# A change to a kernel

A Trainium2 kernel in raw Bass for eight cores. Each change is traced through the code before it is run; then its result is given, and at the end why.

## The inputs

From the reference program:

~~~python
D_MODEL = 1024
BATCH = 1
SEQ = 2048
DEPTH = 1
CHUNK = 64
D_MIX = D_MODEL
D_ATTN = D_MIX // 2
D_LRU = D_MIX - D_ATTN
N_ATTN_HEADS = 8
HEAD_DIM = D_ATTN // N_ATTN_HEADS
N_LRU_BLOCKS = 8
LRU_BLOCK = D_LRU // N_LRU_BLOCKS
LRU_CONV_W = 4
LRU_C = 8.0
LEFT_CHUNKS = 8
BAND = (LEFT_CHUNKS + 1) * CHUNK
MAX_REL = 128
N_REL = (CHUNK - 1) + MAX_REL + 1
D_FF = 2816
FFN_CONV_W = 3
D_IN = 3 * D_ATTN + 2 * D_LRU
ALPHA = (2 * DEPTH) ** 0.25
BETA = (8 * DEPTH) ** -0.25
LN_EPS = 1e-5
NEG_INF = -1e30
kernel_name = "hymba_rglru_chunkattn_convffn_deepnorm"
~~~

The reference program's inputs, by name, type and shape, before any split over the cores:

~~~text
x: float32 [1, 2048, 1024]
ln_in_g: float32 [1024]
ln_in_b: float32 [1024]
w_in: float32 [1, 1024, 2560]
b_in: float32 [1, 2560]
rel_bias: float32 [1, 8, 192]
lru_conv_w: float32 [1, 4, 512]
lru_conv_b: float32 [1, 512]
lru_w_a: float32 [1, 8, 64, 64]
lru_b_a: float32 [1, 512]
lru_w_x: float32 [1, 8, 64, 64]
lru_b_x: float32 [1, 512]
lru_lambda: float32 [1, 512]
w_out: float32 [1, 1024, 1024]
b_out: float32 [1, 1024]
ln1_g: float32 [1, 1024]
ln1_b: float32 [1, 1024]
ffn_w_up: float32 [1, 1024, 5632]
ffn_b_up: float32 [1, 5632]
ffn_conv_w: float32 [1, 3, 5632]
ffn_conv_b: float32 [1, 5632]
ffn_w_down: float32 [1, 2816, 1024]
ffn_b_down: float32 [1, 1024]
ln2_g: float32 [1, 1024]
ln2_b: float32 [1, 1024]
~~~

## The kernel

This version passes the check below. Parts that the changes do not touch are left out, as marked.

~~~python
from contextlib import ExitStack
import numpy as np
import concourse.bass as bass
from concourse import mybir
F32 = mybir.dt.float32
F32R = mybir.dt.float32r
ALU = mybir.AluOpType
ACT = mybir.ActivationFunctionType
AX = mybir.AxisListType
P = 128
CORES = 8
T, D = 2048, 1024
KD = D // P
OWN = T // CORES
HALO = 2
Q = OWN + HALO
DA = 512
NA = DA // P
HEADS, HD = 8, 64
CHUNK, LEFT, MAX_REL = 64, 8, 128
FF = 2816
NF = FF // P
EPS = 1e-5
ALPHA = 2.0 ** 0.25
SCALE = HD ** -0.5
NEG = -1e30
LRU_C = 8.0
CW, FW = 4, 3
NEAR = 2 * P
WIN = LEFT * CHUNK + P
KEYS = WIN + 2 * P
KT = KEYS // P
FIRST_KEY = T - KEYS
BLOCKS = [(0, 256, 0), (256, 384, 512), (640, 512, 0), (1152, 384, 512), (1536, 512, 0)]
NBLK = len(BLOCKS)
UNITS = NBLK * NA
OWN_AT = BLOCKS[-1][1] - Q
TILES = T // P
TILE_OF_BLOCK = [range(b0 // P, (b0 + n) // P) for b0, n, _ in BLOCKS]
HALO_TILE = TILES
SLOT = [4, 5, 1, 2, 3, 0, 6, 4, 5, 1, 2, 3, 4, 5, 0, 6]
COLS = {}
_at = 0
for _name, _n in (("g0", KD), ("b0", KD), ("b_in", 20), ("taps", CW * NA), ("conv_b", NA), ("b_a", NA),
                  ("b_x", NA), ("lam", NA), ("keep", CORES), ("far", HEADS), ("far_halo", 1)):
    COLS[_name] = _at
# ... lines 47 to 53 stand in the diff
JOB_FFN = 29
# ... lines 55 to 61 stand in the diff
    GROUPS += [(_kind, _c, 0), (_kind, _c, 1)] if _kind == "k" else [(_kind, _c, 0)]
    GROUP_END.append(len(GROUPS))
# ... lines 64 to 75 stand in the diff
ATT_STEPS = 2 * HEADS + 7
def window(u):
    return 0 if u == 0 else 1 + ATT[u][1]
def attend_at(u):
    h, half = divmod(u - 6, 2)
    return (h, half) if 0 <= h < HEADS else None
def out_at(u):
# ... lines 83 to 88 left out
R_LRU = R_WXL + 32768
R_Z = R_LRU + 36864
ZP = D + 8
R_RAW = R_Z + 7 * ZP * 4
R_RING = R_RAW + RAW_SLOTS * 4096
R_ROWS = R_RING + 16384
R_XL = R_ROWS + 8192
R_XH = R_XL + 4128
R_GW = R_XH + 4096
# ... lines 98 to 103 left out
    def at(self, offset, name, shape, dt=F32):
        return self.nc.alloc_sbuf_tensor_at(name, [P, *shape], dt, offset=self.base + offset)
# ... lines 106 to 109 left out
class Own:
    def __init__(self, eng, sem):
        self.eng, self.sem, self.n = eng, sem, 0
    def did(self, instruction):
        instruction.then_inc(self.sem, 1)
        self.n += 1
    def wait(self):
        self.eng.wait_ge(self.sem, self.n)
def f32(x):
    return x.bitcast(F32)
# ... lines 120 to 123 left out
def program(nc, io, out):
    stack = ExitStack()
    sem = lambda name, n=None: (stack.enter_context(nc.semaphore(name)) if n is None else
                                [stack.enter_context(nc.semaphore(f"{name}{i}")) for i in range(n)])
# ... lines 128 to 141 left out
    raw = m.at(R_RAW, "raw", [RAW_SLOTS, D])
# ... lines 143 to 145 left out
    gain0 = m.at(R_ROWS, "gain0", [D])
    shift0 = m.at(R_ROWS + 4096, "shift0", [D])
    xl = m.at(R_XL, "xl", [2, CW - 1 + 512])
    halo = m.at(R_XH, "halo", [D])
    gw_hi = m.at(R_GW, "gw_hi", [NA, 2, P], F32R)
    gw_lo = m.at(R_GW + 4096, "gw_lo", [NA, 2, P], F32R)
    keys2 = m.at(R_WXL, "keys2", [HEADS, KEYS], F32R)
    mask = m.at(R_WXL + HEADS * KEYS * 4, "mask", [KEYS], F32R)
# ... lines 154 to 162 stand in the diff
    HB, QZ = 32, 3 * P
    qz_hi = m.at(R_GW, "qz_hi", [QZ], F32R)
    qz_lo = m.at(R_GW + QZ * 4, "qz_lo", [QZ], F32R)
    near_halo = m.at(R_GW + 3072, "near_halo", [NEAR])
    HQ = HEADS * HALO
    hp_hi = m.at(R_GW + 4096, "halo_probs_hi", [5, HQ], F32R)
    hp_lo = m.at(R_GW + 4096 + 320, "halo_probs_lo", [5, HQ], F32R)
# ... lines 170 to 199 left out
    mask_sel = m.little("mask_sel", [3, P], F32R)
# ... lines 201 to 203 left out
    carry = m.little("carry", [NA])
    stats = m.little("stats", [3, 12])
    mean_var = m.little("mean_var", [3, 2])
    z_shift = m.little("z_shift", [3, 1])
    conv0 = m.little("conv_bias", [NA])
    var_eps = m.little("var_eps", [3, 1])
    rstd = m.little("rstd", [3, 1])
# ... lines 211 to 213 left out
    def col(name, i=0):
        return cols[:, COLS[name] + i:COLS[name] + i + 1]
    def z_slot(t):
        return halo[:, :] if t == HALO_TILE else z[:, SLOT[t], 0:D]
    def x_slot(t):
        return 7 if t == HALO_TILE else SLOT[t]
    def rows(t):
        return HALO if t == HALO_TILE else P
    def rows_of(half):
        return slice(HD * half, HD * half + HD)
    def cols_of(at, name, i):
        return cols[at, COLS[name] + i:COLS[name] + i + 1]
    def halo_at(h):
        return slice(HB * h + HQ - HALO, HB * h + HQ)
    def job_place(j):
# ... lines 229 to 237 left out
        if j in JOB_V:
            i = 2 * JOB_V.index(j)
            return flat3(wv_hi[:, i:i + 2, :]), flat3(wv_lo[:, i:i + 2, :])
        if j < JOB_FFN:
            return wo_hi[j - JOB_OUT][:, :], wo_lo[j - JOB_OUT][:, :]
        s = (j - JOB_FFN) % FFN_SLOTS
        return ffn_hi[s][:, :], ffn_lo[s][:, :]
    consts_in, ident_in, rows_in, b_out_in, near_in, near_a_in, near_c_in, valid_in, out_stored = map(sem, (
        "consts_in", "ident_in", "rows_in", "b_out_in", "near_in", "near_a_in", "near_c_in", "valid_in",
# ... lines 247 to 262 stand in the diff
        "attended", "out_hi", "out_lo", "y_lru_hi", "y_lru_lo"))
    (mixed, half_mixed, summed, var1, rstd1, h1_ready, h1_turned, h1_hi, h1_lo, up_done, up_in, up_ready, conv1_done,
     gelu_done, product_done, hid_hi_done, hid_lo_done, down_done, carried2, var2, rstd2, y_ready) = map(sem, (
        "mixed", "half_mixed", "summed", "var1", "rstd1", "h1_ready", "h1_turned", "h1_hi", "h1_lo", "up_done",
# ... lines 267 to 272 stand in the diff
        else:
            eng.wait_ge(w_lo_dve, sum(i not in POOL_JOBS for i in range(j + 1)))
    def wait_place(eng, j):
        if j in JOB_CHUNK:
            i = JOB_CHUNK.index(j)
            if i >= 2:
                eng.wait_ge(proj_done, GROUP_END[i - 2])
            if i == 1:
                eng.wait_ge(h_lo_done, NBLK * KD)
                eng.wait_ge(recur_ready, UNITS - 2)
        elif j in JOB_V:
            eng.wait_ge(y_lru_done, NA)
        elif JOB_OUT <= j < JOB_OUT + 4:
            eng.wait_ge(proj_done, len(GROUPS))
        elif JOB_OUT + 4 <= j < JOB_FFN:
            eng.wait_ge(scored, NU)
        elif j >= JOB_FFN:
            f = j - JOB_FFN
            if f < 3:
                eng.wait_ge(attended, HEADS)
# ... lines 293 to 307 left out
    def norm_tiles(s):
        b, c = divmod(s, NA)
        if b + 2 < NBLK:
            tiles = list(TILE_OF_BLOCK[b + 2])
            return (tiles[0:2], tiles[2:3], tiles[3:4], [])[c]
        return [HALO_TILE] if s == NA * (NBLK - 2) else []
# ... lines 314 to 320 left out
    NORM_ORDER = [t for b in range(2) for t in TILE_OF_BLOCK[b]] + [
        t for s in range(UNITS) for t in norm_tiles(s)]
    assert sorted(NORM_ORDER) == list(range(TILES + 1))
    N0 = len(TILE_OF_BLOCK[0])
# ... lines 325 to 331 left out
    def group_out(g):
        kind, c, part = GROUPS[g]
# ... lines 334 to 336 left out
    RES = [z_slot(14), z_slot(15), halo[:, :]]
    with stack, nc.Block() as block:
        @block.sync
        def _(sp):
            def load_x(t):
                slot = x_slot(t)
                src = io["x_halo"] if t == HALO_TILE else io["x"][bass.ts(t, P), :]
# ... lines 344 to 377 left out
            sp.dma_start(b_out[:, :], io["b_out"].partition_broadcast(P)).then_inc(b_out_in, 16)
            sp.dma_start(near_halo[0:HQ, :], io["near_halo"]).then_inc(near_in, 16)
# ... lines 380 to 382 left out
            sp.wait_ge(carried, 3)
# ... lines 384 to 386 left out
            sp.wait_ge(proj_done, len(GROUPS))
# ... lines 388 to 391 left out
            sp.dma_start(gain1[:, :], io["ln1_g"].partition_broadcast(P)).then_inc(rows_in, 16)
            sp.dma_start(shift1[:, :], io["ln1_b"].partition_broadcast(P)).then_inc(rows_in, 16)
# ... lines 394 to 396 left out
            for dst, name in ((b_down, "ffn_b_down"), (gain2, "ln2_g"), (shift2, "ln2_b")):
                sp.dma_start(dst[:, :], io[name].partition_broadcast(P)).then_inc(rows_in, 16)
            sp.dma_start(ffn_vec[:, :, :], io["ffn_vectors"]).then_inc(rows_in, 16)
            for j in range(JOB_FFN + 6, JOBS):
                load_job(j)
            for i in range(2):
                sp.wait_ge(y_ready, i + 1)
                sp.dma_start(out[bass.ts(i, P), :], RES[i]).then_inc(out_stored, 16)
            sp.wait_ge(out_stored, 32)
        @block.gpsimd
        def _(pool):
            own = Own(pool, own_pool)
            g = nc.gpsimd
            g.memset(minus_half[:, :], -0.5).then_inc(pool_const, 1)
            g.memset(tail[:, :, :], 0.0).then_inc(pool_const, 1)
            pool.wait_ge(pool_const, 2)
            def root_var(r, i):
                own.did(g.tensor_scalar(var_eps[0:r, i, :], mean_var[0:r, i, 1:2], EPS, None, ALU.add))
                own.wait()
                return g.tensor_tensor(out=rstd[0:r, i, :], in0=var_eps[0:r, i, :], in1=minus_half[0:r, :],
                                       op=ALU.pow)
# ... lines 418 to 432 stand in the diff
                g.tensor_tensor(out=lo, in0=raw[:, j % RAW_SLOTS, :], in1=f32(hi), op=ALU.subtract
                                ).then_inc(w_lo_pool, 1)
            def h_low(b, k):
                i = KD * b + k
                pool.wait_ge(h_part_done, i + 1)
                g.tensor_scalar(hT_lo[:, k, h_cols(b)], h_part[:, i % 2, 0:BLOCKS[b][1]], 1.0,
                                col("b0", k), ALU.mult, ALU.add).then_inc(h_lo_done, 1)
            def xl_head(s):
# ... lines 441 to 450 left out
                pool.wait_ge(xl_in, s + 1)
# ... lines 452 to 455 left out
                own.wait()
                g.tensor_copy(tail[:, c, :], xl[:, slot, n:n + CW - 1]).then_inc(xl_ready, 1)
                pool.wait_ge(xl_ready, s + 1)
            def xc_low(s):
                b, _ = divmod(s, NA)
                n = BLOCKS[b][1]
                pool.wait_ge(xc_hi_done, s + 1)
                g.tensor_tensor(out=xc_lo[:, s % 2, 0:n], in0=xc[s % 3][:, 0:n],
                                in1=f32(xc_hi[:, s % 2, 0:n]), op=ALU.subtract).then_inc(xc_lo_done, 1)
            def input_u(s):
# ... lines 466 to 468 left out
                g.tensor_tensor(out=state[:, c, 0:n], in0=state[:, c, 0:n], in1=inflow[:, c, 0:n],
                                op=ALU.mult).then_inc(u_done, 1)
# ... lines 471 to 473 left out
            done_norm = N0 + len(TILE_OF_BLOCK[1])
# ... lines 475 to 488 left out
                    input_u(i)
                xc_low(s)
                for i in now[1:]:
                    input_u(i)
            for stage, i in PROJECT:
                if stage == "u":
# ... lines 495 to 501 stand in the diff
                    own.wait()
                    for kind, at in enumerate((P, 2 * P, 0)):
# ... lines 504 to 524 stand in the diff
                    own.did(g.tensor_scalar(near[h], near[h], col("far", h), None, ALU.subtract))
                    own.wait()
                    step = g.memset(near[h][0:CHUNK, NEAR - CHUNK:NEAR], NEG)
                step.then_inc(near_ready, 1)
            pool.wait_ge(near_in, 32)
            g.tensor_scalar(near_halo[0:HQ, :], near_halo[0:HQ, :],
                            cols[0:HQ, COLS["far_halo"]:COLS["far_halo"] + 1], None, ALU.subtract
                            ).then_inc(near_ready, 1)
            tables((4, 5, 6), near_in, 32)
            tables((0, 1, 2, 3), near_a_in, 16)
            def norm_probs(u):
                r = HQ if u == 0 else P
                pool.wait_ge(recip_done, u + 1)
                g.tensor_scalar(probs[0:r, u % 3, :], probs[0:r, u % 3, :], inv_total[0:r, u % 3, :], 1.0,
                                ALU.mult, ALU.mult).then_inc(normed, 1)
            for u in range(ATT_STEPS + 1):
# ... lines 541 to 547 left out
                if 3 <= u <= 2 * HEADS + 1 and u % 2 == 1:
# ... lines 549 to 554 left out
                    g.tensor_copy(pT_hi[h % 2][:, 0:5, 0:HALO], hp_hi[:, :, cols_h]).then_inc(halo_copied, 1)
                    g.tensor_copy(pT_lo[h % 2][:, 0:5, 0:HALO], hp_lo[:, :, cols_h]).then_inc(halo_copied, 1)
            for i in range(3):
                pool.wait_ge(var1, i + 1)
                root_var(ROWS1[i][0], i).then_inc(rstd1, 1)
            def cut_up(t):
                for part in range(2):
                    pool.wait_ge(up_in, 2 * t + part + 1)
                    edge = up[:, part, t % 2, 0:HALO]
                    g.tensor_scalar(edge, edge, col("keep", CORES - 1), 1.0, ALU.mult, ALU.mult
# ... lines 565 to 572 stand in the diff
        @block.scalar
        def _(act):
            own = Own(act, own_act)
            def weights_hi(j):
# ... lines 577 to 583 stand in the diff
                if b >= 2:
                    act.wait_ge(xl_done, NA * (b - 1))
                nc.scalar.activation(hT_hi[:, k, h_cols(b)], turn_bank(i)[:, 0:BLOCKS[b][1]], ACT.Identity,
                                     scale=col("g0", k), bias=col("b0", k)).then_inc(h_hi_done, 1)
            def xl_evacuate(s):
                b, c = divmod(s, NA)
                n = BLOCKS[b][1]
                act.wait_ge(xl_done, s + 1)
                if s >= 2:
                    act.wait_ge(conv_done, s - 1)
                nc.scalar.activation(xl[:, s % 2, CW - 1:CW - 1 + n], bank(2 + s % 2)[:, 0:n], ACT.Identity,
                                     bias=col("b_in", 3 * NA + c)).then_inc(xl_in, 1)
# ... lines 596 to 598 left out
                nc.scalar.activation(xc[s % 3][:, 0:n], bank(2 + s % 2)[:, 0:n], ACT.Identity,
                                     scale=col("taps", NA * (CW - 1) + c), bias=conv0[:, c:c + 1]
                                     ).then_inc(xc_in, 1)
            def gates(s):
# ... lines 603 to 608 left out
                own.wait()
                if s == 0:
                    act.wait_ge(rates_ready, 2)
                if b > 0:
                    act.wait_ge(scan_done, NA * (b - 1) + c + 1)
                rt = lambda row: rate[:, row, c:c + 1]
                nc.scalar.activation(decay[:, c, 0:n], r, ACT.Exp, scale=rt(0), bias=rt(0))
                nc.scalar.activation(state[:, c, 0:n], r, ACT.Exp, scale=rt(1), bias=rt(1))
                nc.scalar.activation(r, r, ACT.Tanh, scale=rt(2), bias=rt(2)).then_inc(gate_act_done, 1)
            def root(b):
                n = BLOCKS[b][1]
# ... lines 620 to 633 stand in the diff
                for b, k in turn_blocks(s):
# ... lines 635 to 640 stand in the diff
                if s in FRONT_JOBS:
                    weights_hi(FRONT_JOBS[s])
            def project_high(gr):
                kind, c, part = GROUPS[gr]
                src = group_out(gr)
                act.wait_ge(proj_done, gr + 1)
                if kind == "k":
                    for half in range(2):
                        at = rows_of(half)
# ... lines 650 to 668 stand in the diff
                if stage == "gate":
                    gates(i)
                if stage == "root":
                    root(i)
                if stage == "y_lru":
                    act.wait_ge(valid_in, 16)
                    act.wait_ge(mask_done, 1)
# ... lines 676 to 684 stand in the diff
            act.wait_ge(proj_done, len(GROUPS))
            nc.scalar.activation(y_hi[:, NA:KD, :], gl[:, :, :], ACT.Copy).then_inc(y_lru_hi, 1)
            def exponent(u):
                r = HQ if u == 0 else P
                act.wait_ge(max_done, u + 1)
                if u >= 3:
                    act.wait_ge(probs_turned, u - 2)
                nc.scalar.activation(probs[0:r, u % 3, :], pair[u % 2][0:r, 0:WIN], ACT.Exp,
                                     bias=neg_max[0:r, u % 3, :], accum_out=total[0:r, u % 3, :]
                                     ).then_inc(exp_done, 1)
            def split_high(u):
                act.wait_ge(probs_turned, u + 1)
                if u == 0:
                    nc.scalar.activation(hp_hi[:, :, :], pair[2][:, 0:5 * HQ].rearrange("p (j q) -> p j q", j=5),
                                         ACT.Copy).then_inc(split_hi, 1)
# ... lines 700 to 706 left out
            for u in range(ATT_STEPS + 1):
# ... lines 708 to 711 left out
                if (h := out_at(u)) is not None:
                    rows_h = slice(HD * (h % 2), HD * (h % 2) + HD)
                    act.wait_ge(attended, h + 1)
                    nc.scalar.activation(y_hi[rows_h, h // 2, :], bank(6 + h % 2)[rows_h, 0:Q], ACT.Identity,
                                         bias=cols[rows_h, COLS["b_in"] + 2 * NA + h // 2:
                                                   COLS["b_in"] + 2 * NA + h // 2 + 1]).then_inc(out_hi, 1)
# ... lines 718 to 734 left out
            act.wait_ge(rows_in, 128)
            for t in range(NF):
                for part in range(2):
# ... lines 738 to 740 left out
                    nc.scalar.activation(up[:, part, t % 2, :], bank((2 * t + part) % 4)[:, 0:Q], ACT.Identity,
                                         bias=ffn_vec[:, FW + 1, t + part * NF:t + part * NF + 1]
# ... lines 743 to 746 left out
                gate = conv[:, 1, t % 2, :]
                nc.scalar.activation(gate, gate, ACT.Gelu_apprx_tanh).then_inc(gelu_done, 1)
                if t + 2 < NF:
                    weights_hi(JOB_FFN + 3 * (t + 2) + 2)
                hidden_high(t)
        @block.vector
        def _(dve):
            own = Own(dve, own_dve)
            v = nc.vector
            def weights_lo(j):
                hi, lo = job_place(j)
# ... lines 758 to 765 stand in the diff
                own.wait()
                v.bn_aggr(mean_var[0:r, i, :], stats[0:r, i, :]).then_inc(ready, 1)
            def layer_norm(a, r, i, gain, shift, ready, n, done):
                dve.wait_ge(ready[0], n)
                own.did(v.scalar_tensor_tensor(a, a, mean_var[0:r, i, 0:1], gain[0:r, :], ALU.subtract, ALU.mult))
                own.wait()
                dve.wait_ge(ready[1], n)
                v.scalar_tensor_tensor(a, a, rstd[0:r, i, :], shift[0:r, :], ALU.mult, ALU.add
                                       ).then_inc(done, 1)
            def stats_of(n):
# ... lines 776 to 779 left out
                if n >= 3:
                    dve.wait_ge(z_ready, n - 2)
                mean_and_var(z_slot(t)[0:rows(t), :], rows(t), n % 3, var_ready)
            def h_partial(b, k):
                i = KD * b + k
                dve.wait_ge(h_hi_done, i + 1)
                if i >= 2:
                    dve.wait_ge(h_lo_done, i - 1)
                n = BLOCKS[b][1]
                v.scalar_tensor_tensor(h_part[:, i % 2, 0:n], turn_bank(i)[:, 0:n], col("g0", k),
                                       f32(hT_hi[:, k, h_cols(b)]), ALU.mult, ALU.subtract
                                       ).then_inc(h_part_done, 1)
            def convolve(s):
                b, c = divmod(s, NA)
                n = BLOCKS[b][1]
                dst = xc[s % 3][:, 0:n]
                dve.wait_ge(xc_in, s + 1)
                dve.wait_ge(xl_ready, s + 1)
                for k in range(CW - 1):
                    if k:
                        own.wait()
                    step = v.scalar_tensor_tensor(dst, xl[:, s % 2, k:k + n], col("taps", NA * k + c), dst,
# ... lines 802 to 804 left out
                step.then_inc(conv_done, 1)
# ... lines 806 to 808 left out
                v.tensor_copy(xc_hi[:, s % 2, 0:n], dst).then_inc(xc_hi_done, 1)
# ... lines 810 to 819 left out
            def scan(s):
# ... lines 821 to 831 left out
                step = v.tensor_tensor_scan(h, decay[:, c, 0:n], h, before, ALU.mult, ALU.add)
                if b < NBLK - 1:
                    own.did(step)
                    own.wait()
                    step = v.tensor_copy(carry[:, c:c + 1], state[:, c, n - 1:n])
# ... lines 837 to 846 left out
                chain(v.tensor_scalar(cols[:, COLS["b_in"]:COLS["b_in"] + NA],
                                      cols[:, COLS["b_in"]:COLS["b_in"] + NA], SCALE, None, ALU.mult))
                half = cols[:, COLS["b_a"]:COLS["b_x"] + NA]
                v.tensor_scalar(half, half, 0.5, None, ALU.mult).then_inc(rates_ready, 1)
            def rates():
# ... lines 852 to 866 left out
                v.tensor_scalar(acc, acc, -LRU_C, None, ALU.mult).then_inc(rates_ready, 1)
            dve.wait_ge(consts_in, 16)
            lam = cols[:, COLS["lam"]:COLS["lam"] + NA]
            v.scalar_tensor_tensor(soft[:, 0, :], lam, -1.0, lam, ALU.mult, ALU.max).then_inc(soft_act, 1)
# ... lines 871 to 875 left out
            done_norm = N0 + len(TILE_OF_BLOCK[1])
# ... lines 877 to 886 left out
            for s in range(UNITS):
# ... lines 888 to 897 left out
                    gated(i)
                convolve(s)
                if s in FRONT_JOBS:
                    weights_lo(FRONT_JOBS[s])
            def project_low(gr):
                kind, c, part = GROUPS[gr]
# ... lines 904 to 912 stand in the diff
                    for half in range(2):
                        at, other, h = rows_of(half), rows_of(1 - half), 2 * c + half
                        step = v.scalar_tensor_tensor(keys2[other, h, cols_k], src[at, :],
                                                      cols_of(at, "b_in", NA + c), f32(keys2[at, h, cols_k]),
                                                      ALU.add, ALU.subtract)
                    step.then_inc(proj_lo, 1)
                if kind == "q":
                    dve.wait_ge(mask_done, 1)
# ... lines 921 to 931 stand in the diff
                                    ).then_inc(proj_lo, 1)
            for stage, i in PROJECT:
                if stage == "gate":
                    gated(i)
                if stage == "scan":
# ... lines 937 to 958 stand in the diff
            v.tensor_tensor(out=y_lo[:, NA:KD, :], in0=gl[:, :, :], in1=f32(y_hi[:, NA:KD, :]), op=ALU.subtract
                            ).then_inc(y_lru_lo, 1)
            def maximum(u):
                r = HQ if u == 0 else P
                sc = pair[u % 2][0:r, :]
                dve.wait_ge(scored, u + 1)
                if u == 0:
                    dve.wait_ge(near_ready, 1)
                    table = near_halo[0:HQ, :]
                else:
                    h, _ = ATT[u]
                    dve.wait_ge(near_ready, 4 if h == HEADS - 1 else 3)
# ... lines 971 to 973 left out
                own.wait()
                v.tensor_reduce(neg_max[0:r, u % 3, :], sc[:, 0:WIN], AX.X, ALU.max, negate=True
                                ).then_inc(max_done, 1)
            def invert_total(u):
                r = HQ if u == 0 else P
                dve.wait_ge(exp_done, u + 1)
                v.reciprocal(inv_total[0:r, u % 3, :], total[0:r, u % 3, :]).then_inc(recip_done, 1)
            def split_low(u):
                dve.wait_ge(split_hi, u + 1)
                if u == 0:
                    dst, hi = hp_lo[:, :, :], hp_hi[:, :, :]
                else:
                    h, i = ATT[u]
                    at = (slice(None), slice(1 + i, 6 + i), slice(HALO + P * i, HALO + P * (i + 1)))
                    dst, hi = pT_lo[h % 2][at], pT_hi[h % 2][at]
                n = 5 * HQ if u == 0 else WIN
                v.tensor_tensor(out=dst, in0=pair[2][:, 0:n].rearrange("p (j q) -> p j q", j=5), in1=f32(hi),
                                op=ALU.subtract).then_inc(split_lo, 1)
# ... lines 992 to 1012 left out
            def turn_low(i):
                r, c0, _ = ROWS1[i]
# ... lines 1015 to 1018 left out
            for i, (r, _, n) in enumerate(ROWS1):
                res = RES[i][0:r, :]
# ... lines 1021 to 1025 left out
                else:
# ... lines 1027 to 1033 left out
                    own.wait()
                    v.bn_aggr(mean_var[0:r, i, :], stats[0:r, i, :]).then_inc(var1, 1)
# ... lines 1036 to 1041 left out
            def convolve_up(t, part):
                vec = lambda row: ffn_vec[:, row, t + part * NF:t + part * NF + 1]
                src, dst = up[:, part, t % 2, :], conv[:, part, t % 2, :]
# ... lines 1045 to 1048 left out
                own.wait()
                own.did(v.scalar_tensor_tensor(dst, src[:, 1:1 + OWN], vec(1), dst, ALU.mult, ALU.add))
                own.wait()
                v.scalar_tensor_tensor(dst, src[:, 2:2 + OWN], vec(2), dst, ALU.mult, ALU.add
                                       ).then_inc(conv1_done, 1)
            dve.wait_ge(rows_in, 128)
            for t in range(NF):
# ... lines 1056 to 1059 left out
                gate = conv[:, 1, t % 2, :]
                dve.wait_ge(gelu_done, t + 1)
                v.tensor_tensor(out=gate, in0=gate, in1=conv[:, 0, t % 2, :], op=ALU.mult
                                ).then_inc(product_done, 1)
                if t == 1:
                    dve.wait_ge(h1_ready, 3)
                    for i in range(2):
                        v.scalar_tensor_tensor(RES[i], RES[i], ALPHA, b_down[:, :], ALU.mult, ALU.add
                                               ).then_inc(carried2, 1)
# ... lines 1069 to 1074 stand in the diff
                own.did(v.tensor_tensor(out=RES[i], in0=RES[i], in1=pair[2 + i][:, :], op=ALU.add))
                own.wait()
                mean_and_var(RES[i], P, i, var2)
                layer_norm(RES[i], P, i, gain2, shift2, (var2, rstd2), i + 1, y_ready)
        @block.tensor
        def _(pe):
            pe.wait_ge(ident_in, 16)
            def turn(b, k):
                i = KD * b + k
                pe.wait_ge(z_ready, TILE_OF_BLOCK[b][-1] + 1)
                if i >= 6:
                    before = i - 6 if i < KD else i - 2
                    pe.wait_ge(h_part_done, before + 1)
# ... lines 1088 to 1090 left out
                last.then_inc(turned, 1)
            def xl_product(s):
                b, c = divmod(s, NA)
                n = BLOCKS[b][1]
                if s >= 2:
                    pe.wait_ge(xc_in, s - 1)
                for k in range(KD):
                    if c == 0:
                        pe.wait_ge(h_lo_done, KD * b + k + 1)
# ... lines 1100 to 1104 left out
                last.then_inc(xl_done, 1)
# ... lines 1106 to 1128 left out
            def bank_free(gr):
                if gr < 2:
                    pe.wait_ge(h_part_done, NBLK * KD)
                elif gr < 4:
                    pe.wait_ge(xc_in, UNITS)
                elif GROUPS[gr - 4][0] == "g":
                    pe.wait_ge(proj_hi, gr - 3)
                else:
                    pe.wait_ge(proj_lo, SPLIT_GROUPS[gr - 3])
            for stage, i in PROJECT:
                if stage == "gate":
                    gates(i)
                if stage == "chunk":
                    wait_low(pe, JOB_CHUNK[i])
                    for gr in range(GROUP_END[i - 1] if i else 0, GROUP_END[i]):
                        kind, _, part = GROUPS[gr]
# ... lines 1145 to 1150 left out
                        last.then_inc(proj_done, 1)
                if stage == "value":
                    gr = V_GROUP + i
                    c0 = 512 + P * i if i < 3 else P * (i - 3)
                    bank_free(gr)
                    for k in range(KD):
                        if i == 0 and k % 2 == 0:
                            wait_low(pe, JOB_V[k // 2])
# ... lines 1159 to 1161 left out
                    last.then_inc(proj_done, 1)
            def scores(u):
                w = window(u)
                if u == 1:
                    pe.wait_ge(proj_lo, SPLIT_GROUPS[-1])
                if u >= 2:
                    pe.wait_ge(exp_done, u - 1)
                if u == 0:
                    kind = 2
                    terms = [(qz[:, (HB - HALO) * h + HQ - HALO:(HB - HALO) * h + HQ - HALO + P], h)
# ... lines 1172 to 1178 stand in the diff
                                     stop=False)
                for n, (q, h) in enumerate(terms):
                    for lo, hi in ((0, 512), (512, WIN)):
                        keys = slice(w * P + lo, w * P + hi)
                        last = nc.tensor.matmul(pair[u % 2][:, lo:hi], q, keys2[:, h, keys], start=False,
                                                stop=n == len(terms) - 1)
# ... lines 1185 to 1194 left out
            def attend(h, part):
# ... lines 1196 to 1199 left out
                seen = [(2, 0, Q), (3, 0, Q), (4, 0, Q), (1, 0, HALO + P), (0, 0, HALO), (5, HALO, Q),
                        (6, HALO + P, Q)]
                for n, (j, lo, hi) in list(enumerate(seen))[3 * part:3 + 4 * part]:
                    vs = (v_hi[:, j, bass.ts(h // 2, P)], v_lo[:, j, bass.ts(h // 2, P)])
                    last = three_passes(nc.tensor, bank(6 + h % 2)[:, lo:hi], *vs, pT_hi[h % 2][:, j, lo:hi],
                                        pT_lo[h % 2][:, j, lo:hi], n == 0, n == KT - 1)
                if part:
# ... lines 1207 to 1212 stand in the diff
                if (now := attend_at(u)) is not None:
                    attend(*now)
                if 0 <= u - TURN_LAG < NU:
                    turn_probs(u - TURN_LAG)
            def mix(i, halves=(0, 1)):
                _, c0, n = ROWS1[i]
# ... lines 1219 to 1221 left out
                for k in OUT_ORDER:
                    if i == 0:
                        wait_low(pe, JOB_OUT + k)
# ... lines 1225 to 1234 left out
            def turn_h1(i):
                r, _, _ = ROWS1[i]
# ... lines 1237 to 1250 left out
            def up_product(t, part):
# ... lines 1252 to 1255 left out
                wait_low(pe, JOB_FFN + f)
# ... lines 1257 to 1287 left out
def host_layout(inputs):
# ... lines 1289 to 1293 left out
    chunk = lambda w, c0: w[:, c0:c0 + P].reshape(KD, P, P).transpose(1, 0, 2).reshape(P, D)
# ... lines 1295 to 1318 left out
    at = lambda dist: np.clip(dist, -(CHUNK - 1), MAX_REL) + CHUNK - 1
# ... lines 1320 to 1327 left out
    cores = []
    for c in range(CORES):
        start = T - OWN * (c + 1)
        own = dict(shared)
# ... lines 1332 to 1344 left out
def kernel(**inputs):
# ... lines 1346 to 1348 left out
    cores = [{f"in_{name}": v for name, v in core.items()} for core in host_layout(inputs)]
    io = {name[3:]: nc.dram_tensor(name, v.shape, F32, kind="ExternalInput").ap()
# ... lines 1351 to 1355 left out
~~~

## The check

Each version is built for the chip and then run in the instruction-level simulator with its race detector on. The run must end, and the outputs must be finite and agree with the reference within bounds. A version can fail by a data race, a semaphore race, a deadlock, NaN or inf, wrong values, a read of memory that it has not written, or a refusal by the build. The simulator fills memory that was never written with NaN and refuses most reads of bytes that still belong to an earlier tile.

## Change 1, to the kernel above

~~~diff
--- before.py
+++ after.py
@@ -47,7 +47,8 @@
     _at += _n
 NCOLS = _at
 JOB_XL, JOB_GATES = 0, 4
-CHUNKS = [(kind, c) for kind in "kgq" for c in range(NA)]
+CHUNKS = [("k", 0), ("k", 1), ("g", 0), ("g", 1), ("k", 2), ("g", 2), ("g", 3), ("q", 0), ("q", 1), ("q", 2),
+          ("q", 3), ("k", 3)]
 JOB_CHUNK = list(range(5, 17))
 JOB_V = [17, 18, 19, 20]
 JOB_OUT = 21
@@ -55,7 +56,7 @@
 JOBS = JOB_FFN + 3 * NF
 RAW_SLOTS = 3
 FFN_SLOTS = 10
-POOL_JOBS = {JOB_V[1], JOB_V[3], JOB_OUT + 5, JOB_OUT + 7} | {JOB_FFN + 3 * t + 2 for t in range(2, NF)}
+POOL_JOBS = {JOB_V[1], JOB_V[3], JOB_OUT + 5, JOB_OUT + 7}
 GROUPS = []
 GROUP_END = []
 for _kind, _c in CHUNKS:
@@ -64,12 +65,18 @@
 V_GROUP = len(GROUPS)
 GROUPS += [("v", _j, 0) for _j in range(KT)]
 SPLIT_GROUPS = [sum(k != "g" for k, _, _ in GROUPS[:g]) for g in range(len(GROUPS) + 1)]
-PROJECT = [("gate", 18), ("w", 6), ("chunk", 0), ("w", 7), ("gate", 19),
-           ("chunk", 1), ("w", 8), ("root", 4), ("u", 16), ("u", 17), ("u", 18), ("u", 19), ("scan", 16),
-           ("scan", 17), ("scan", 18), ("scan", 19), ("chunk", 2), ("w", 9), ("chunk", 3), ("w", 10), ("h0", 0), ("chunk", 4), ("w", 11),
-           ("chunk", 5), ("w", 12), ("chunk", 6), ("w", 13), ("chunk", 7), ("w", 14), ("chunk", 8),
-           ("w", 15), ("y_lru", 0), ("chunk", 9), ("w", 16), ("w", 17), ("chunk", 10), ("w", 18), ("chunk", 11),
-           ("w", 19), ("w", 20), ("value", 0), ("carry", 0)] + [("value", j) for j in range(1, KT)]
+PROJECT = [("gate", 18), ("w", 6), ("chunk", 0), ("group", 0), ("group", 1), ("w", 7), ("gate", 19),
+           ("chunk", 1), ("group", 2), ("group", 3), ("w", 8), ("root", 4), ("u", 16), ("u", 17), ("u", 18), ("u", 19),
+           ("scan", 16), ("scan", 17), ("scan", 18), ("scan", 19), ("zero", 0),
+           ("chunk", 2), ("w", 9), ("group", 4), ("chunk", 3), ("w", 10), ("group", 5),
+           ("res", 0), ("res", 1), ("res", 2),
+           ("chunk", 4), ("group", 6), ("w", 11), ("group", 7), ("chunk", 5), ("w", 12), ("group", 8),
+           ("chunk", 6), ("w", 13), ("group", 9), ("y_lru", 0), ("chunk", 7), ("w", 14), ("group", 10),
+           ("chunk", 8), ("w", 15), ("group", 11), ("chunk", 9), ("w", 16), ("group", 12),
+           ("chunk", 10), ("group", 13), ("w", 17), ("w", 18), ("q_halo", 0), ("chunk", 11), ("group", 14), ("w", 19),
+           ("w", 20), ("group", 15), ("res", 3), ("value", 0)] + [("value", j) for j in range(1, KT)]
+assert [k for k, _, _ in GROUPS[:V_GROUP]] == list("kkkkggkkggqqqqkk")
+LAST_G = max(i for i, (kind, _) in enumerate(CHUNKS) if kind == "g")
 ATT = [("halo", 0)] + [(h, i) for h in range(HEADS) for i in range(2)]
 NU = len(ATT)
 TURN_LAG = 2
@@ -154,9 +161,9 @@
     valid_raw = m.at(R_XL, "valid_raw", [KEYS])
     wv_hi = m.at(R_LRU, "wv_hi", [KD, DA], F32R)
     wv_lo = m.at(R_LRU + 16384, "wv_lo", [KD, DA], F32R)
-    q_both = m.at(R_Z + ZP * 4, "q_both", [HEADS, OWN], F32R)
-    q_rest = m.at(R_Z + ZP * 4 + HEADS * OWN * 4, "q_rest", [HEADS, OWN], F32R)
-    gl = m.at(R_Z + ZP * 4 + 2 * HEADS * OWN * 4, "gl", [NA, Q])
+    q_both = m.at(R_Z + ZP * 4, "q_both", [HEADS, Q], F32R)
+    q_rest = m.at(R_Z + ZP * 4 + HEADS * Q * 4, "q_rest", [HEADS, Q], F32R)
+    gl = m.at(R_Z + ZP * 4 + 2 * HEADS * Q * 4, "gl", [NA, Q])
     b_out = m.at(R_LRU + 32768, "b_out", [D])
     v_hi = m.at(R_RING, "v_hi", [KT, DA], F32R)
     v_lo = m.at(R_RING + KT * DA * 4, "v_lo", [KT, DA], F32R)
@@ -247,16 +254,16 @@
         "out_stored"))
     x_in, raw_in = sem("x_in", 8), sem("raw_in", RAW_SLOTS)
     w_hi_done, w_lo_dve, w_lo_pool = map(sem, ("w_hi_done", "w_lo_dve", "w_lo_pool"))
-    (var_ready, rstd_ready, z_ready, turned, h_hi_done, h_part_done, h_lo_done, xl_done, xl_in, xl_ready,
+    (var_ready, rstd_ready, z_coef, z_ready, turned, h_hi_done, h_part_done, h_lo_done, xl_done, xl_in, xl_ready,
      conv_done, xc_hi_done, xc_lo_done, gates_done, gate_act_done, recur_ready, root_done, u_done,
      scan_done) = map(sem, (
-        "var_ready", "rstd_ready", "z_ready", "turned", "h_hi_done", "h_part_done", "h_lo_done",
+        "var_ready", "rstd_ready", "z_coef", "z_ready", "turned", "h_hi_done", "h_part_done", "h_lo_done",
         "xl_done", "xl_in", "xl_ready", "conv_done", "xc_hi_done", "xc_lo_done", "gates_done",
         "gate_act_done", "recur_ready", "root_done", "u_done", "scan_done"))
-    (pool_const, soft_act, rates_ready, proj_done, proj_hi, proj_lo, mask_done, q_zeroed, h0_done, carried, y_lru_done,
-     valid_done, near_ready, xc_in, q_scaled, recip_done, down_tile) = map(sem, (
-        "pool_const", "soft_act", "rates_ready", "proj_done", "proj_hi", "proj_lo", "mask_done", "q_zeroed", "h0_done",
-        "carried", "y_lru_done", "valid_done", "near_ready", "xc_in", "q_scaled", "recip_done", "down_tile"))
+    (pool_const, soft_act, rates_ready, proj_done, proj_hi, proj_lo, mask_done, q_halo_done, res_row, carried, y_lru_done,
+     valid_done, near_ready, xc_in, recip_done, down_tile) = map(sem, (
+        "pool_const", "soft_act", "rates_ready", "proj_done", "proj_hi", "proj_lo", "mask_done", "q_halo_done", "res_row",
+        "carried", "y_lru_done", "valid_done", "near_ready", "xc_in", "recip_done", "down_tile"))
     (scored, max_done, exp_done, normed, probs_turned, split_hi, split_lo, halo_copied, attended, out_hi,
      out_lo, y_lru_hi, y_lru_lo) = map(sem, (
         "scored", "max_done", "exp_done", "normed", "probs_turned", "split_hi", "split_lo", "halo_copied",
@@ -267,6 +274,8 @@
         "up_in", "up_ready", "conv1_done", "gelu_done", "product_done", "hid_hi_done", "hid_lo_done",
         "down_done", "carried2", "var2", "rstd2", "y_ready"))
     own_act, own_dve, own_pool = map(sem, ("own_act", "own_dve", "own_pool"))
+    def weight_scale(j):
+        return SCALE if j in JOB_CHUNK and CHUNKS[JOB_CHUNK.index(j)][0] == "q" else 1.0
     def wait_low(eng, j):
         if j in POOL_JOBS:
             eng.wait_ge(w_lo_pool, sum(i in POOL_JOBS for i in range(j + 1)))
@@ -418,15 +427,11 @@
             def norm_of(n):
                 t = NORM_ORDER[n]
                 r, i = rows(t), n % 3
-                a = z_slot(t)[0:r, :]
                 pool.wait_ge(var_ready, n + 1)
                 own.did(root_var(r, i))
                 own.wait()
-                own.did(g.tensor_scalar(z_shift[0:r, i, :], mean_var[0:r, i, 0:1], rstd[0:r, i, :], -1.0,
-                                        ALU.mult, ALU.mult))
-                own.wait()
-                g.tensor_scalar(a, a, rstd[0:r, i, :], z_shift[0:r, i, :], ALU.mult, ALU.add
-                                ).then_inc(z_ready, 1)
+                g.tensor_scalar(z_shift[0:r, i, :], mean_var[0:r, i, 0:1], rstd[0:r, i, :], -1.0,
+                                ALU.mult, ALU.mult).then_inc(z_coef, 1)
             def weights_lo(j):
                 hi, lo = job_place(j)
                 pool.wait_ge(w_hi_done, j + 1)
@@ -495,7 +500,7 @@
                     input_u(i)
                 if stage == "w" and i in POOL_JOBS:
                     weights_lo(i)
-                if stage == "h0":
+                if stage == "zero":
                     pool.wait_ge(xl_done, UNITS)
                     own.did(g.memset(f32(mask[:, :]), 0.0))
                     own.did(g.memset(f32(mask_sel[:, :, :]), 0.0))
@@ -504,21 +509,18 @@
                         row = slice(32 * (kind + 1), 32 * (kind + 1) + 1)
                         own.did(g.memset(f32(mask[row, at:at + CHUNK]), NEG))
                         own.did(g.memset(f32(mask_sel[row, kind, CHUNK if kind < 2 else 0:P]), 1.0))
-                    g.memset(f32(mask_sel[0:1, :, :]), 1.0)
+                    own.did(g.memset(f32(mask_sel[0:1, :, :]), 1.0))
                     own.wait()
-                    g.memset(f32(q_rest[:, :, :]), 0.0).then_inc(mask_done, 1)
-                    pool.wait_ge(rows_in, 32)
                     pool.wait_ge(turned, KD * NBLK)
-                    pool.wait_ge(z_ready, TILES + 1)
-                    for t in (14, 15, HALO_TILE):
-                        a = z_slot(t)[0:rows(t), :]
-                        own.did(g.tensor_tensor(out=a, in0=a, in1=gain0[0:rows(t), :], op=ALU.mult))
-                        own.wait()
-                        g.tensor_tensor(out=a, in0=a, in1=shift0[0:rows(t), :], op=ALU.add
-                                        ).then_inc(h0_done, 1)
+                    own.did(g.memset(f32(q_rest[:, :, :]), 0.0))
                     pool.wait_ge(gates_done, UNITS)
-                    g.memset(f32(qz_hi[:, :]), 0.0).then_inc(q_zeroed, 1)
-                    g.memset(f32(qz_lo[:, :]), 0.0).then_inc(q_zeroed, 1)
+                    own.did(g.memset(f32(qz_hi[:, :]), 0.0))
+                    g.memset(f32(qz_lo[:, :]), 0.0).then_inc(mask_done, 1)
+                if stage == "q_halo":
+                    pool.wait_ge(proj_lo, SPLIT_GROUPS[GROUP_END[JOB_CHUNK.index(15)]])
+                    for dst, src in ((qz_hi, q_both), (qz_lo, q_rest)):
+                        blocks = dst[:, 0:HB * HEADS].rearrange("p (h n) -> p h n", h=HEADS)
+                        g.tensor_copy(blocks[:, :, HQ - HALO:HQ], f32(src[:, :, 0:HALO])).then_inc(q_halo_done, 1)
             def tables(heads, loaded, count):
                 pool.wait_ge(loaded, count)
                 for h in heads:
@@ -565,8 +567,6 @@
                                     ).then_inc(up_ready, 1)
             for t in range(NF):
                 cut_up(t)
-                if t + 2 < NF:
-                    weights_lo(JOB_FFN + 3 * (t + 2) + 2)
             for i in range(2):
                 pool.wait_ge(var2, i + 1)
                 root_var(P, i).then_inc(rstd2, 1)
@@ -577,7 +577,8 @@
                 hi, _ = job_place(j)
                 act.wait_ge(raw_in[j % RAW_SLOTS], 16 * (j // RAW_SLOTS + 1))
                 wait_place(act, j)
-                nc.scalar.activation(hi, raw[:, j % RAW_SLOTS, :], ACT.Copy).then_inc(w_hi_done, 1)
+                nc.scalar.activation(hi, raw[:, j % RAW_SLOTS, :], ACT.Copy, scale=weight_scale(j)
+                                     ).then_inc(w_hi_done, 1)
             def h_high(b, k):
                 i = KD * b + k
                 act.wait_ge(turned, i + 1)
@@ -620,14 +621,28 @@
                 act.wait_ge(recur_ready, NA * b + NA)
                 nc.scalar.activation(state[:, :, 0:n], state[:, :, 0:n], ACT.Sqrt, scale=0.25
                                      ).then_inc(root_done, 1)
+            def normalise(n):
+                t = NORM_ORDER[n]
+                r, i = rows(t), n % 3
+                a = z_slot(t)[0:r, :]
+                act.wait_ge(z_coef, n + 1)
+                nc.scalar.activation(a, a, ACT.Identity, scale=rstd[0:r, i, :], bias=z_shift[0:r, i, :]
+                                     ).then_inc(z_ready, 1)
             act.wait_ge(soft_act, 1)
             nc.scalar.activation(soft[:, 1, :], soft[:, 0, :], ACT.Exp, scale=-1.0).then_inc(soft_act, 1)
-            for j in range(3):
-                weights_hi(j)
+            for n in range(N0):
+                normalise(n)
+            weights_hi(0)
+            weights_hi(1)
+            normalise(N0)
+            weights_hi(2)
             for k in range(KD):
                 h_high(0, k)
                 if k == 3:
                     weights_hi(3)
+            done_norm = N0 + len(TILE_OF_BLOCK[1])
+            for n in range(N0 + 1, done_norm):
+                normalise(n)
             weights_hi(JOB_GATES)
             act.wait_ge(rates_ready, 1)
             for s in range(UNITS):
@@ -635,6 +650,9 @@
                     h_high(b, k)
                 for i in gate_units(s):
                     gates(i)
+                for _ in norm_tiles(s - 1) if s else ():
+                    normalise(done_norm)
+                    done_norm += 1
                 xl_evacuate(s)
                 if s >= 5 and (s - 5) % NA == 0:
                     root((s - 5) // NA)
@@ -650,19 +668,14 @@
                         step = nc.scalar.activation(keys2[at, 2 * c + half, KEY_PARTS[part][1]], src[at, :],
                                                     ACT.Identity, bias=cols_of(at, "b_in", NA + c))
                 if kind == "q":
-                    act.wait_ge(q_zeroed, 2)
-                    act.wait_ge(q_scaled, c + 1)
                     for half in range(2):
                         at, h = rows_of(half), 2 * c + half
-                        nc.scalar.activation(qz_hi[at, halo_at(h)], src[at, 0:HALO], ACT.Copy)
-                        step = nc.scalar.activation(q_both[at, h, :], src[at, HALO:Q], ACT.Copy)
+                        step = nc.scalar.activation(q_both[at, h, :], src[at, :], ACT.Identity,
+                                                    bias=cols_of(at, "b_in", c))
                 if kind == "g":
                     step = nc.scalar.activation(gl[:, c, :], src, ACT.Gelu_apprx_tanh,
                                                 bias=col("b_in", 4 * NA + c))
                 if kind == "v":
-                    if c == 0:
-                        act.wait_ge(h0_done, 3)
-                        act.wait_ge(valid_done, 1)
                     step = nc.scalar.activation(v_hi[:, c, :], src, ACT.Copy)
                 step.then_inc(proj_hi, 1)
             for stage, i in PROJECT:
@@ -676,9 +689,8 @@
                     nc.scalar.activation(mask[0:1, :], valid_raw[0:1, :], ACT.Copy).then_inc(valid_done, 1)
                 if stage == "w":
                     weights_hi(i)
-                if stage == "chunk":
-                    for gr in range(GROUP_END[i - 1] if i else 0, GROUP_END[i]):
-                        project_high(gr)
+                if stage == "group":
+                    project_high(i)
                 if stage == "value":
                     project_high(V_GROUP + i)
             act.wait_ge(y_lru_done, NA)
@@ -758,8 +770,12 @@
                 if j in POOL_JOBS:
                     return
                 dve.wait_ge(w_hi_done, j + 1)
-                v.tensor_tensor(out=lo, in0=raw[:, j % RAW_SLOTS, :], in1=f32(hi), op=ALU.subtract
-                                ).then_inc(w_lo_dve, 1)
+                src = raw[:, j % RAW_SLOTS, :]
+                if weight_scale(j) == 1.0:
+                    step = v.tensor_tensor(out=lo, in0=src, in1=f32(hi), op=ALU.subtract)
+                else:
+                    step = v.scalar_tensor_tensor(lo, src, weight_scale(j), f32(hi), ALU.mult, ALU.subtract)
+                step.then_inc(w_lo_dve, 1)
             def mean_and_var(src, r, i, ready):
                 own.did(v.bn_stats(stats[0:r, i, 0:6], src[:, 0:D // 2]))
                 own.did(v.bn_stats(stats[0:r, i, 6:12], src[:, D // 2:D]))
@@ -904,9 +920,6 @@
                 if kind == "g":
                     return
                 src = group_out(gr)
-                if kind == "q":
-                    dve.wait_ge(proj_done, gr + 1)
-                    v.tensor_scalar(src, src, SCALE, col("b_in", c), ALU.mult, ALU.add).then_inc(q_scaled, 1)
                 dve.wait_ge(proj_hi, gr + 1)
                 if kind == "k":
                     cols_k = KEY_PARTS[part][1]
@@ -921,11 +934,8 @@
                     for half in range(2):
                         at, other, h = rows_of(half), rows_of(1 - half), 2 * c + half
                         v.tensor_copy(q_both[other, h, :], f32(q_both[at, h, :]))
-                        v.tensor_copy(qz_hi[other, halo_at(h)], f32(qz_hi[at, halo_at(h)]))
-                        v.tensor_tensor(out=qz_lo[at, halo_at(h)], in0=src[at, 0:HALO],
-                                        in1=f32(qz_hi[at, halo_at(h)]), op=ALU.subtract)
-                        step = v.tensor_tensor(out=q_rest[at, h, :], in0=src[at, HALO:Q], in1=f32(q_both[at, h, :]),
-                                               op=ALU.subtract)
+                        step = v.scalar_tensor_tensor(q_rest[at, h, :], src[at, :], cols_of(at, "b_in", c),
+                                                      f32(q_both[at, h, :]), ALU.add, ALU.subtract)
                     step.then_inc(proj_lo, 1)
                 if kind == "v":
                     v.tensor_tensor(out=v_lo[:, c, :], in0=src, in1=f32(v_hi[:, c, :]), op=ALU.subtract
@@ -937,22 +947,29 @@
                     scan(i)
                 if stage == "w":
                     weights_lo(i)
-                if stage == "carry":
+                if stage == "res" and i == 0:
+                    dve.wait_ge(rows_in, 32)
                     dve.wait_ge(b_out_in, 16)
-                    for n, t in enumerate((14, 15, HALO_TILE)):
-                        dve.wait_ge(h0_done, n + 1)
-                        a = z_slot(t)[0:rows(t), :]
-                        v.scalar_tensor_tensor(a, a, ALPHA, b_out[0:rows(t), :], ALU.mult, ALU.add
-                                               ).then_inc(carried, 1)
+                    v.scalar_tensor_tensor(b_out[:, :], shift0[:, :], ALPHA, b_out[:, :], ALU.mult, ALU.add
+                                           ).then_inc(res_row, 1)
+                    dve.wait_ge(turned, KD * NBLK)
+                    dve.wait_ge(z_ready, TILES + 1)
+                if stage == "res" and i:
+                    t = (14, 15, HALO_TILE)[i - 1]
+                    r = rows(t)
+                    a = z_slot(t)[0:r, :]
+                    own.did(v.scalar_tensor_tensor(a, a, ALPHA, gain0[0:r, :], ALU.mult, ALU.mult))
+                    own.wait()
+                    dve.wait_ge(res_row, 1)
+                    v.tensor_tensor(out=a, in0=a, in1=b_out[0:r, :], op=ALU.add).then_inc(carried, 1)
                 if stage == "y_lru":
-                    dve.wait_ge(proj_hi, GROUP_END[2 * NA - 1])
+                    dve.wait_ge(proj_hi, GROUP_END[LAST_G])
                     dve.wait_ge(scan_done, UNITS)
                     for c in range(NA):
                         v.tensor_tensor(out=gl[:, c, :], in0=gl[:, c, :],
                                         in1=state[:, c, OWN_AT:OWN_AT + Q], op=ALU.mult).then_inc(y_lru_done, 1)
-                if stage == "chunk":
-                    for gr in range(GROUP_END[i - 1] if i else 0, GROUP_END[i]):
-                        project_low(gr)
+                if stage == "group":
+                    project_low(i)
                 if stage == "value":
                     project_low(V_GROUP + i)
             dve.wait_ge(y_lru_hi, 1)
@@ -1069,6 +1086,8 @@
                 dve.wait_ge(hid_hi_done, t + 1)
                 v.tensor_tensor(out=hid_lo[:, t % 2, :], in0=gate, in1=f32(hid_hi[:, t % 2, :]), op=ALU.subtract
                                 ).then_inc(hid_lo_done, 1)
+                if t + 2 < NF:
+                    weights_lo(JOB_FFN + 3 * (t + 2) + 2)
             dve.wait_ge(carried2, 2)
             for i in range(2):
                 dve.wait_ge(down_tile, i + 1)
@@ -1172,7 +1191,8 @@
                              for h in range(HEADS) for qz in (qz_hi, qz_lo)]
                 else:
                     h, kind = ATT[u]
-                    terms = [(q[:, h, bass.ts(kind, P)], h) for q in (q_both, q_rest)]
+                    mine = slice(HALO + P * kind, HALO + P * (kind + 1))
+                    terms = [(q[:, h, mine], h) for q in (q_both, q_rest)]
                 for lo, hi in ((0, 512), (512, WIN)):
                     keys = slice(w * P + lo, w * P + hi)
                     nc.tensor.matmul(pair[u % 2][:, lo:hi], mask_sel[:, kind, :], mask[:, keys], start=True,
@@ -1207,6 +1227,7 @@
                     last.then_inc(attended, 1)
             pe.wait_ge(proj_lo, SPLIT_GROUPS[-2])
             pe.wait_ge(valid_done, 1)
+            pe.wait_ge(q_halo_done, 2)
             for u in range(ATT_STEPS + 1):
                 if u < NU:
                     scores(u)
~~~

### Trace

1. Diff in order.
 - `CHUNKS` is reordered. `POOL_JOBS` loses its FFN jobs. `PROJECT` splits "chunk" (PE) from "group" (ACT, DVE) and adds "zero", "res" and "q_halo".
 - `q_both` and `q_rest` grow to `[HEADS, Q]`, and `gl` moves up.
 - `z_coef`, `res_row` and `q_halo_done` arrive; `q_zeroed`, `h0_done` and `q_scaled` go.
 - `weight_scale` folds SCALE into the q weights.
 - Pool: `norm_of` stops at `z_shift`; the h0 arithmetic leaves; qz is filled by copies.
 - ACT: gains `normalise`; q evacuates with a bias.
 - DVE: scaled `weights_lo`, q split, residual, FFN low parts.
 - PE: query slices start at HALO, with one more wait.

2. Space. ZP*4 = 4128 bytes. `q_both` runs from 4128 to 12384, `q_rest` to 20640 and `gl` (4*258*4 = 4128) to 24768. Slot 6 starts at 6*4128 = 24768. Tiles 14 and 15 sit in slots 0 and 6, so the residual rows are untouched: an exact fit.

3. Do the group numbers agree? Chunk ends are 2, 4, 5, 6, 8, 9, 10, 11, 12, 13, 14, 16. `LAST_G` = 6, so the y_lru stage waits `proj_hi` 10, which is group 9 and is listed just before it. Job 15 is chunk 10, with end 14, and `SPLIT_GROUPS[14]` = 14 - 4 = 10, reached by DVE at group 13.

4. Does the new order deadlock over banks?
 - First trips: gr 4 needs `proj_lo` 1 and gr 5 needs 2, both met by groups 0 and 1.
 - Middle: gr 8 needs `proj_hi` 5; gr 10 needs `SPLIT_GROUPS[7]` = 5, which is group 6.
 - Last: gr 14 needs `proj_lo` 7 and gr 15 needs 8, groups 10 and 11.
 - ACT `weights_hi` waits: w11 (i=6) needs `proj_done` 8; w14 (i=9) needs 11, whose weights are job 12, already split; w16 needs 13, on job 14. w17 needs `y_lru_done` 4, issued on DVE before w14.
 Every awaited item precedes its waiter.

5. The norm handover. Pool writes rstd and `z_shift` at n%3 and ACT reads both. Can Pool overwrite slot n%3 for n+3 too soon? `norm_of(n+3)` waits `var_ready` n+4, whose statistics first take `dve.wait_ge(z_ready, n - 2)`, here z_ready n+1, now raised by ACT's `normalise(n)`. The reuse is ordered. Per-partition SBUF scale and bias operands are legal on ScalarE.

6. Count of normalise calls: 0, 1, then 2, then 3 and 4, then tiles of s-1: 4+3+4+1 = 12, total 17 = TILES+1. The halo is at s=12, done by ACT at s=13.

7. Can ACT wait on itself? Block 2 ends at tile 8, normalised at s=3 after that trip's `h_high` calls. A turn of block 2 in trip 3 would lock. `turn_blocks` is left out. The visible wait `act.wait_ge(xl_done, NA * (b - 1))` asks for 4, after product 3, which suits trips from 4 on. ACT also puts `normalise(N0)` between weights 1 and 2; the matching DVE prologue is left out. No printed line contradicts it.

8. q arithmetic. SCALE = 0.125. hi rounds 0.125*raw; lo is 0.125*raw minus hi. The b_in columns for q are multiplied by SCALE before `rates_ready`, and ACT waits `rates_ready` 1. The old form, src*SCALE + col, gives the same sum. `scalar_tensor_tensor` takes one PSUM tensor, one SBUF tensor and a [P,1] scalar, the same shape of call as the k branch.

9. `q_rest`'s other half must be zero. Pool memsets it after `turned` 40; then qz_lo's memset raises `mask_done`. The Trainium skill says each Q7 serves its queue in strict FIFO and completion needs all eight cores, so that count covers the earlier memsets. DVE takes `mask_done` before the q split.

10. qz copies. `blocks[:, :, 14:16]` with stride 32 equals `halo_at(h)`. Sources are all 128 partitions: both halves of `q_both`, and `q_rest` with its zero half. Pool waits `proj_lo` 10, and DVE had waited `proj_hi`, so ACT's writes are covered too. The memset itself waits `gates_done` 20, since qz overlays `gw_hi`. PE adds `q_halo_done` 2. PE slices HALO+128*kind to at most 258 stay in range.

11. Removed waits at v: `h0_done` 3 and `valid_done`. v_lo starts at R_RING+14336 and runs to +28672, over gain0, shift0 (from +16384) and `valid_raw` (+24576). The gain and shift readers are now DVE's own res stages; res 3 ends in front of value 0, and its first operation is awaited through `own.wait()`. `valid_raw` is read by ACT before its v groups, and v_lo follows `proj_hi`. The overlay holds.

12. Residual: b_out becomes ALPHA*shift0 + b_out, then a = a*ALPHA*gain0 + that row. Same value as before. `res_row` 1 orders the row; `z_ready` 17 and `turned` 40 order the in-place write.

13. Is b_out there in time? Res 0 waits `b_out_in` after w10, where carry waited after w20. If SP issues the b_out load behind load_job(14), which presumably needs job 11's low part for its raw slot, DVE would stop for ever. SP's job loads are in the left-out lines, so the order is not visible. Similarly y_lru asks for `valid_in` a little sooner. The placing of res 3 after group 15 keeps `carried` 3 behind all chunk groups for SP.

14. FFN. DVE now splits job 3(t+2)+2 after `hid_hi_done` t+1. ACT writes its high part before `hidden_high(t)`, so it exists. `w_lo_dve` still counts in job order if the up jobs are split earlier in the trip (lines left out), and `wait_low` recomputes from `POOL_JOBS`.

15. Weighing. The printed lines close every reuse and count. The open risk is a hang at `dve.wait_ge(b_out_in, 16)`, with the ACT prologue and `turn_blocks` next. The riskiest new access is the ACT read of `z_shift` and rstd, closed by the `z_ready` wait in `stats_of`. A pass is the likelier forecast, with deadlock second.

Verdict before the run: it passes the check (chance of passing: 66 in 100).

### Result

The version passed the check. It also gave the right result on a Trainium2 chip.

## Why change 1 passed

A near version failed with a data race:

~~~text
RaceCondition: Serialization hazard (Pool instruction with Q7 core 0 writing SBUF partitions 32-47 then Pool instruction with Q7 core 2 writing SBUF partitions 32-47): the earlier instruction is Pool instruction #202 and engine Pool is only synchronized with Pool instructions through #200 when the current instruction issues; two Q7 cores both reading, or both writing, the same 16 SBUF partitions at the same time can corrupt data and hang the Pool engine (seen on trn2 hardware). Make the Pool engine wait for the earlier instruction's completion before it issues the current one.
Earlier instruction:
[cut]
~~~

From that version to this one:

~~~diff
--- before.py
+++ after.py
@@ -511,4 +511,5 @@
                         own.did(g.memset(f32(mask_sel[row, kind, CHUNK if kind < 2 else 0:P]), 1.0))
                     own.did(g.memset(f32(mask_sel[0:1, :, :]), 1.0))
+                    own.wait()
                     pool.wait_ge(turned, KD * NBLK)
                     own.did(g.memset(f32(q_rest[:, :, :]), 0.0))
~~~

The easiest break is in stage "zero", on the Pool engine. The row memsets use `slice(32 * (kind + 1), 32 * (kind + 1) + 1)`, so they start at partitions 32, 64 and 96. Cores are counted from an operand's start partition, so core 0 does each of them. The next memset that reaches those partitions, of `q_rest[:, :, :]`, starts at partition 0, and there core 2 serves partitions 32-47. Two cores then write the same 16 partitions. The bytes differ, but the message's rule is about the partitions.

The line that keeps it right is the `own.wait()` after `own.did(g.memset(f32(mask_sel[0:1, :, :]), 1.0))`. It waits for every counted row memset before the `q_rest` one issues. `pool.wait_ge(turned, KD * NBLK)` counts TensorE work and cannot stand in for it.

The near version lacks exactly that line, and its message names core 0 then core 2 on partitions 32-47, with Pool known complete only through #200 while #202 is earlier. In this stage only the row memsets of kind 0 start at partition 32, and the `q_rest` memset is the first after them that starts at partition 0 and covers partitions 32-47, so these make the pair. The Trainium skill's GPSIMD page also says that consecutive Pool instructions are no barrier between cores. The later `qz_hi` and `qz_lo` memsets start at partition 0, so their core map matches that of `q_rest`.

The trace in hindsight. The forecast was right. Yet the deciding line went untested: step 9 took the memsets as covered by `mask_done`, which holds for other engines that wait on that count, but it never asked which core serves partition 32 in consecutive Pool memsets. Step 15 accordingly named `z_shift` and rstd as the riskiest access, so the pass was forecast without this reason. Step 7 leaned on the left-out `turn_blocks` and DVE prologue, step 13 on left-out SP loads, and step 14 partly on left-out FFN lines. The run ended with right values, which settles the feared hang at `dve.wait_ge(b_out_in, 16)` and the other ordering doubts for this version.

To carry over. When Pool memsets that start at partition 32, 64 or 96 are followed by one that starts at partition 0 and reaches those partitions, check that Pool waits for their completion in between, even if the buffers differ.
